# A change to a kernel

A Trainium2 kernel in Tile. Each change is traced through the code before it is run; then its result is given, and at the end why.

## The inputs

From the reference program:

~~~python
D_MODEL = 1024
BATCH = 1
SEQ = 1024
DEPTH = 1
SB_HEADS = 8
SB_HEAD_DIM = 64
SB_WIDTH = SB_HEADS * SB_HEAD_DIM
Q_BLOCK = 128
HG_HEADS = 4
HG_KEY_DIM = 128
HG_VAL_DIM = 128
HG_KEY_WIDTH = HG_HEADS * HG_KEY_DIM
HG_WIDTH = HG_HEADS * HG_VAL_DIM
HG_CHUNK = 64
MIX_WIDTH = SB_WIDTH + HG_WIDTH
FFN_HIDDEN = -(-8 * D_MODEL // (3 * 256)) * 256
IN_SIZES = (SB_WIDTH, SB_WIDTH, SB_WIDTH, HG_KEY_WIDTH, HG_KEY_WIDTH,
            HG_WIDTH, HG_WIDTH, D_MODEL, D_MODEL)
IN_WIDTH = sum(IN_SIZES)
EPS = 1e-6
kernel_name = "stickbreaking_hgrn2_gated_hybrid_block"
_drawn_inputs = setup_inputs
def setup_inputs(seed: int = 0) -> dict:
    key = jax.random.key(seed)
    ks = jax.random.split(key, 13)
    n = jax.random.normal
    f32 = jnp.float32
    return {
        "x": n(ks[0], (BATCH, SEQ, D_MODEL), f32),
        "norm1_g": 1.0 + 0.02 * n(ks[1], (DEPTH, D_MODEL), f32),
        "w_in": n(ks[2], (DEPTH, D_MODEL, IN_WIDTH), f32) * D_MODEL ** -0.5,
        "q_norm_g": 1.0 + 0.02 * n(ks[3], (DEPTH, SB_HEAD_DIM), f32),
        "k_norm_g": 1.0 + 0.02 * n(ks[4], (DEPTH, SB_HEAD_DIM), f32),
        "lb_table": 0.5 * n(ks[5], (DEPTH + 1, HG_KEY_WIDTH), f32),
        "hg_norm_g": 1.0 + 0.02 * n(ks[6], (DEPTH, HG_VAL_DIM), f32),
        "w_branch": n(ks[7], (DEPTH, MIX_WIDTH, D_MODEL), f32) * SB_WIDTH ** -0.5,
        "w_out": n(ks[8], (DEPTH, D_MODEL, D_MODEL), f32) * D_MODEL ** -0.5,
        "norm2_g": 1.0 + 0.02 * n(ks[9], (DEPTH, D_MODEL), f32),
        "w_ffn_gate": n(ks[10], (DEPTH, D_MODEL, FFN_HIDDEN), f32) * D_MODEL ** -0.5,
        "w_ffn_up": n(ks[11], (DEPTH, D_MODEL, FFN_HIDDEN), f32) * D_MODEL ** -0.5,
        "w_ffn_down": n(ks[12], (DEPTH, FFN_HIDDEN, D_MODEL), f32) * FFN_HIDDEN ** -0.5,
    }
def setup_inputs(seed=0):
    import zlib
    import numpy as np
    out = dict(_drawn_inputs(seed))
    spreads = {}
    factors = {'norm1_g': 3.997,
     'q_norm_g': 23.23,
     'k_norm_g': 32.13,
     'lb_table': 2.899,
     'hg_norm_g': 8.0,
     'norm2_g': 12.999}
    for name, (base, spread) in spreads.items():
        noise = np.random.default_rng([zlib.crc32(name.encode()), seed]).standard_normal(out[name].shape)
        drawn = base * np.exp(spread * noise) if base else spread * noise
        out[name] = __import__('jax').numpy.asarray(drawn.astype(out[name].dtype))
    for name, factor in factors.items():
        out[name] = (out[name] * factor).astype(out[name].dtype)
    return out
~~~

## The kernel

This version passes the check below. Parts that the changes do not touch are left out, as marked.

~~~python
from contextlib import ExitStack
import concourse.bass as bass
import concourse.tile as tile
from concourse import mybir
from concourse._compat import with_exitstack
from concourse.masks import make_identity
F32 = mybir.dt.float32
F32R = mybir.dt.float32r
I8 = mybir.dt.int8
U8 = mybir.dt.uint8
AF = mybir.ActivationFunctionType
ALU = mybir.AluOpType
PSUM = bass.MemoryType.PSUM
DRAM = bass.MemoryType.DRAM
P = 128
S = 1024
D = 1024
KT = D // P
HALF = 512
NFT = 22
NP = NFT // 2
EPS = 1e-6
NEG = -float(2.0**100)
LEVELS = [64, 32, 16, 8, 4, 2, 1]
GROUP = 3
ORDER = [1, 6, 2, 5, 7, 4, 3]
NGATE = 10
NT = 9
NA = 8
V_N1, V_N2, V_Q, V_K, V_HG, V_LB = 0, 8, 16, 17, 18, 19
V_W = 27
@with_exitstack
def hybrid_block(ctx: ExitStack, tc, xT, wi, wb, wo, wg, wu, wd, vec, outT):
    nc = tc.nc
    nc.scalar.preload_act_table_set("natural_log_exp_and_others")
    const = ctx.enter_context(tc.tile_pool(name="const", bufs=1))
    wpool = ctx.enter_context(tc.tile_pool(name="wpool", bufs=4))
    psum_st = ExitStack()
    psum = psum_st.enter_context(tc.tile_pool(name="psum", bufs=2, space=PSUM))
    dpool = ctx.enter_context(tc.tile_pool(name="dpool", bufs=1, space=DRAM))
    def bank(tag, bufs):
        return psum.tile([P, 512], F32, tag=tag, bufs=bufs, name=tag)
    def pj():
        return bank("pj", 2)
    def pz():
        return bank("z", 3)
    def pm():
        return bank("ms", 3)
    vt = const.tile([P, V_W], F32, name="vt")
    nc.sync.dma_start(vt, vec)
    def load_w(src, pool=None):
        t = (pool or wpool).tile([P, 1024], F32, tag="w", bufs=2, name="w32")
        nc.sync.dma_start(t, src)
        return t
    def split(src, pool=None, hi_eng="act", tags=("oh", "ol")):
        pool = pool or wpool
        hi = pool.tile([P, 512], F32R, tag=tags[0], name=tags[0])
        lo = pool.tile([P, 512], F32R, tag=tags[1], name=tags[1])
        if hi_eng == "pool":
            nc.gpsimd.tensor_scalar(hi, src, 1.0, 0.0, op0=ALU.mult, op1=ALU.add)
        else:
            nc.scalar.copy(hi, src)
        nc.vector.tensor_tensor(lo, src, hi.bitcast(F32), op=ALU.subtract)
        return hi, lo
    def get_w(src, hi_eng="act"):
        t = load_w(src)
        return [split(t[:, 512 * i:512 * i + 512], hi_eng=hi_eng) for i in range(2)]
    c1 = ExitStack()
    const1 = c1.enter_context(tc.tile_pool(name="const1", bufs=1, side="right"))
    ident = const1.tile([P, P], F32, name="ident")
    make_identity(nc, ident)
    ident_r = const1.tile([P, P], F32R, name="ident_r")
    nc.vector.tensor_copy(ident_r, ident)
    ones_r = const.tile([P, P], F32R, name="ones_r")
    bones_r = const1.tile([P, P], F32R, name="bones_r")
    mask_r = const1.tile([P, P], F32R, name="mask_r")
    eps_t = const.tile([P, 1], F32, name="eps_t")
    one_t = const.tile([P, 1], F32, name="one_t")
    qg = const.tile([P, 1], F32, name="qg")
    lb = const.tile([P, 4], F32, name="lb")
    omlb = const.tile([P, 4], F32, name="omlb")
    nomlb = const.tile([P, 4], F32, name="nomlb")
    lvl_mask = []
    nc.vector.memset(eps_t, EPS)
    nc.vector.memset(one_t, 1.0)
    with tc.tile_pool(name="setup", bufs=1) as sp:
        t = sp.tile([P, P], F32, tag="t", name="t")
        nc.vector.memset(t, 1.0)
        nc.vector.tensor_copy(ones_r, t)
        t2 = sp.tile([P, P], F32, tag="t2", name="t2")
        nc.vector.memset(t2, 0.0)
        nc.vector.memset(t2[0:64, 0:64], 1.0)
        nc.vector.memset(t2[64:128, 64:128], 1.0)
        nc.vector.tensor_copy(bones_r, t2)
        t3 = sp.tile([P, P], F32, tag="t3", name="t3")
        nc.gpsimd.memset(t3, NEG)
        nc.gpsimd.affine_select(
            out=t3, in_=t3, pattern=[[1, P]], compare_op=ALU.is_ge, fill=0.0,
            base=0, channel_multiplier=-1)
        nc.vector.tensor_copy(mask_r, t3)
        for m in LEVELS:
            mk = const1.tile([P, 4, 64 // m, m], I8, name=f"mk{m}")
            nc.gpsimd.memset(mk, 1.0)
            nc.gpsimd.affine_select(
                out=mk, in_=mk, pattern=[[0, 4], [-2 * m, 64 // m], [0, m]],
                compare_op=ALU.is_ge, fill=0.0, base=0, channel_multiplier=1)
            nc.gpsimd.affine_select(
                out=mk, in_=mk, pattern=[[0, 4], [2 * m, 64 // m], [0, m]],
                compare_op=ALU.is_ge, fill=0.0, base=m - 1, channel_multiplier=-1)
            lvl_mask.append(mk.bitcast(U8))
        nc.vector.tensor_scalar(qg, vt[:, V_Q:V_Q + 1], 0.125, None, op0=ALU.mult)
        l0, l1 = vt[:, V_LB:V_LB + 4], vt[:, V_LB + 4:V_LB + 8]
        mx = sp.tile([P, 4], F32, tag="mx", name="mx")
        e0 = sp.tile([P, 4], F32, tag="e0", name="e0")
        e1 = sp.tile([P, 4], F32, tag="e1", name="e1")
# ... lines 116 to 122 left out
        nc.vector.tensor_tensor(lb, e0, e1, op=ALU.mult)
        nc.vector.tensor_scalar(omlb, lb, -1.0, 1.0, op0=ALU.mult, op1=ALU.add)
        nc.vector.tensor_scalar(nomlb, omlb, -1.0, None, op0=ALU.mult)
    def hs(h):
        return slice(h * HALF, (h + 1) * HALF)
    def mm3(out, w, kts, a, h, first=True, last=True):
        n = len(kts)
        for i, (kw, ka) in enumerate(kts):
            hi, lo = w[kw // 4]
            ws = slice(kw % 4 * P, (kw % 4 + 1) * P)
            nc.tensor.matmul(out, hi[:, ws], a[ka][0][:, hs(h)], start=first and i == 0, stop=False)
            nc.tensor.matmul(out, hi[:, ws], a[ka][1][:, hs(h)], start=False, stop=False)
            nc.tensor.matmul(out, lo[:, ws], a[ka][0][:, hs(h)], start=False,
                             stop=last and i == n - 1)
    full = [(k, k) for k in range(KT)]
    def rstd_of(dst, ss, n):
        nc.scalar.activation(dst, ss, AF.Ln, bias=eps_t, scale=1.0 / n)
        nc.scalar.activation(dst, dst, AF.Exp, scale=-0.5)
    def block_norm(src, gcol, dst, tmp):
        for h in range(2):
            ss = pm()
            for k in range(KT):
                sq = tmp.tile([P, HALF], F32, tag="sq", name="sq")
                sh = tmp.tile([P, HALF], F32R, tag="sqh", name="sqh")
                sl = tmp.tile([P, HALF], F32R, tag="sql", name="sql")
                nc.scalar.activation(sq, src[k][:, hs(h)], AF.Square)
                nc.gpsimd.tensor_scalar(sh, sq, 1.0, 0.0, op0=ALU.mult, op1=ALU.add)
                nc.vector.tensor_tensor(sl, sq, sh.bitcast(F32), op=ALU.subtract)
                nc.tensor.matmul(ss, ones_r, sh, start=k == 0, stop=False)
                nc.tensor.matmul(ss, ones_r, sl, start=False, stop=k == KT - 1)
            r = tmp.tile([P, HALF], F32, tag="rs", name="rs")
            rstd_of(r, ss, D)
            for k in range(KT):
                y = tmp.tile([P, HALF], F32, tag="sq", name="y")
                nc.vector.scalar_tensor_tensor(
                    y, src[k][:, hs(h)], vt[:, gcol + k:gcol + k + 1], r,
                    op0=ALU.mult, op1=ALU.mult)
                hi, lo = dst[k]
                nc.scalar.copy(hi[:, hs(h)], y)
                nc.vector.tensor_tensor(lo[:, hs(h)], y, hi[:, hs(h)].bitcast(F32),
                                        op=ALU.subtract)
    def a_set(pool):
        return [(pool.tile([P, S], F32R, name=f"ah{k}"), pool.tile([P, S], F32R, name=f"al{k}"))
                for k in range(KT)]
    o_d = [dpool.tile([P, S], F32, name=f"o_d{i}") for i in range(KT)]
    sig_d = [dpool.tile([P, S], F32, name=f"sig_d{i}") for i in range(2 * KT)]
    act_d = [dpool.tile([P, 4 * HALF], F32, name=f"act_d{i}") for i in range(NP)]
    h_d = [dpool.tile([P, S], F32, name=f"h_d{i}") for i in range(KT)]
    xst = ExitStack()
    xn = a_set(xst.enter_context(tc.tile_pool(name="xnp", bufs=1)))
    with tc.tile_pool(name="prep", bufs=1) as pp, tc.tile_pool(name="prept", bufs=3) as pt:
        x32 = [pp.tile([P, S], F32, name=f"x32_{k}") for k in range(KT)]
        for h in range(2):
            for k in range(KT):
                nc.sync.dma_start(x32[k][:, hs(h)], xT[k][:, hs(h)])
        block_norm(x32, V_N1, xn, pt)
    with ExitStack() as st1:
        stk = st1.enter_context(tc.tile_pool(name="stk", bufs=1))
        att = st1.enter_context(tc.tile_pool(name="att", bufs=3))
        hgp = st1.enter_context(tc.tile_pool(name="hgp", bufs=1))
        def sigmoid_parts(x, tmp, tag):
            a = tmp(tag)
            nc.scalar.activation(a, x, AF.Abs)
            nc.scalar.activation(a, a, AF.Exp, scale=-1.0)
            nc.scalar.activation(a, a, AF.Ln, bias=one_t)
            nc.vector.scalar_tensor_tensor(a, x, 0.0, a, op0=ALU.min, op1=ALU.subtract)
            nc.scalar.activation(a, a, AF.Exp)
            return a
        def proj(col):
            w = get_w(wi[col], "pool")
            for h in range(2):
                ps = pj()
                mm3(ps, w, full, xn, h)
                yield h, ps
        def att_in(j, out):
            nat = {}
            for nm, col, g in (("q", j, qg), ("k", 4 + j, vt[:, V_K:V_K + 1])):
                hi = stk.tile([P, S], F32R, tag="h" + nm, name="nat_hi")
                lo = stk.tile([P, S], F32R, tag="l" + nm, name="nat_lo")
                nat[nm] = (hi, lo)
                for h, ps in proj(col):
                    x = att.tile([P, HALF], F32, tag="aa", bufs=NA, name="qx")
                    nc.scalar.copy(x, ps)
                    sq = att.tile([P, HALF], F32, tag="aa", bufs=NA, name="qsq")
                    nc.scalar.activation(sq, x, AF.Square)
                    sh = att.tile([P, HALF], F32R, tag="th", bufs=2, name="qsh")
                    sl = att.tile([P, HALF], F32R, tag="tl", bufs=2, name="qsl")
                    nc.gpsimd.tensor_scalar(sh, sq, 1.0, 0.0, op0=ALU.mult, op1=ALU.add)
                    nc.vector.tensor_tensor(sl, sq, sh.bitcast(F32), op=ALU.subtract)
                    ss = pm()
                    nc.tensor.matmul(ss, bones_r, sh, start=True, stop=False)
                    nc.tensor.matmul(ss, bones_r, sl, start=False, stop=True)
                    rstd_of(sq, ss, 64)
                    nc.vector.scalar_tensor_tensor(x, x, g, sq, op0=ALU.mult, op1=ALU.mult)
                    nc.scalar.copy(hi[:, hs(h)], x)
                    nc.vector.tensor_tensor(lo[:, hs(h)], x, hi[:, hs(h)].bitcast(F32),
                                            op=ALU.subtract)
                    yield
            vx = stk.tile([P, S], F32, tag="vx", name="vx")
            for h, ps in proj(8 + j):
                nc.scalar.copy(vx[:, hs(h)], ps)
                yield
            out["nat"], out["vx"] = nat, vx
        def att_stack(data):
            nat = data["nat"]
            qs = [stk.tile([P, S], F32R, tag=f"qs{e}", name=f"qs{e}") for e in range(2)]
            ks = [[stk.tile([P, S], F32R, tag=f"ks{e}{i}", name=f"ks{e}{i}")
                   for i in range(2)] for e in range(2)]
            for e in range(2):
                for i in range(2):
                    nc.sync.dma_start(qs[e][64 * i:64 * i + 64].bitcast(F32),
                                      nat["q"][i][64 * e:64 * e + 64].bitcast(F32))
                for i in range(2):
                    for d in range(2):
                        nc.sync.dma_start(ks[e][i][64 * d:64 * d + 64].bitcast(F32),
                                          nat["k"][i][64 * e:64 * e + 64].bitcast(F32))
            vx = data["vx"]
            vv = stk.tile([P, 8, 4, 64], F32R, tag="vv", name="vv")
# ... lines 241 to 251 left out
        def attention(j, data):
            qs, ks, vv = data["qs"], data["ks"], data["vv"]
            for sb in range(4):
                ot = att.tile([P, 256], F32, tag="ot", bufs=2, name="ot")
                for e in range(2):
                    wt = {}
                    for tb in (2 * sb, 2 * sb + 1):
# ... lines 259 to 261 left out
                        for c0, c1 in spans:
# ... lines 263 to 271 left out
                            a = att.tile([P, 512], F32, tag="aa", bufs=NA, name="aa")[:, :w]
# ... lines 273 to 276 left out
                            c = att.tile([P, 512], F32, tag="aa", bufs=NA, name="cc")[:, :w]
# ... lines 278 to 282 left out
                            y = att.tile([P, 512], F32, tag="ww", bufs=5, name="ww")[:, :w]
# ... lines 284 to 288 left out
                    for p in range(sb + 1):
# ... lines 290 to 299 left out
                        th = att.tile([P, 512], F32R, tag="th", bufs=2, name="th")
                        tl = att.tile([P, 512], F32R, tag="tl", bufs=2, name="tl")
# ... lines 302 to 313 left out
                    tmp = att.tile([P, 256], F32, tag="pvt", bufs=1, name="pvt")
# ... lines 315 to 318 left out
        def tl(tag, shape=(P, HALF), dt=F32, bufs=1):
            if tuple(shape) == (P, HALF) and tag[0] != "x":
                return hgp.tile(list(shape), dt, tag="t", bufs=NT, name=tag)
            return hgp.tile(list(shape), dt, tag=tag, bufs=bufs, name=tag)
        def hg_in(hd, xs, names):
            for nm in names:
                for h, ps in proj({"q": 12, "f": 16, "i": 20, "g": 24}[nm] + hd):
                    x = tl("x" + nm, bufs=2)
                    nc.scalar.copy(x, ps)
                    xs[nm, h] = x
                    yield
        def hgrn(hd, xs):
# ... lines 331 to 333 left out
            for h in range(2):
# ... lines 335 to 439 left out
                yield step
        def gate(i, tmp):
            for h, ps in proj(28 + i):
                x = tmp("xf", bufs=2)
                nc.scalar.copy(x, ps)
                s = sigmoid_parts(x, tmp, "sg")
                nc.sync.dma_start(sig_d[i][:, hs(h)], s)
                yield
        def chain(gens, n):
            for g in gens:
                for _ in g:
                    yield 1.0 / n
        def run(gens):
            prog = [0.0] * len(gens)
            live = set(range(len(gens)))
            while live:
                i = min(live, key=lambda k: prog[k])
                try:
                    prog[i] += next(gens[i])
                except StopIteration:
                    live.discard(i)
# ... lines 461 to 475 left out
    op_ = st2.enter_context(tc.tile_pool(name="opool", bufs=1, side="right", reuse_waits="tile"))
    mt = st2.enter_context(tc.tile_pool(name="mt", bufs=2, side="right", reuse_waits="tile"))
    oo = []
    for k in range(KT):
        t = mt.tile([P, S], F32, tag="ld", bufs=2, name="o32")
        nc.sync.dma_start(t, o_d[k])
        hi = op_.tile([P, S], F32R, name=f"oh{k}")
        lo = op_.tile([P, S], F32R, name=f"ol{k}")
        nc.scalar.copy(hi, t)
        nc.vector.tensor_tensor(lo, t, hi.bitcast(F32), op=ALU.subtract)
        oo.append((hi, lo))
    for i in range(NGATE, 2 * KT):
        for _ in gate(i, lambda t, bufs=2: mt.tile([P, HALF], F32, tag=t, bufs=2, name=t)):
# ... lines 489 to 491 left out
    mx = a_set(mst.enter_context(tc.tile_pool(name="mxp", bufs=1, reuse_waits="tile")))
    for i in range(KT):
        w = get_w(wb[i])
        s0 = mt.tile([P, S], F32, tag="s0", bufs=1, name="s0")
        s1 = mt.tile([P, S], F32, tag="s1", bufs=1, name="s1")
        nc.sync.dma_start(s0, sig_d[i])
        nc.sync.dma_start(s1, sig_d[KT + i])
        for h in range(2):
            y0, y1 = pj(), pz()
            mm3(y0, w, full[:4], oo, h)
            mm3(y1, w, full[4:], oo, h)
            t0 = mt.tile([P, HALF], F32, tag="t0", name="t0")
            t1 = mt.tile([P, HALF], F32, tag="t1", name="t1")
            nc.vector.tensor_tensor(t0, y0, s0[:, hs(h)], op=ALU.mult)
            nc.vector.tensor_tensor(t1, y1, s1[:, hs(h)], op=ALU.mult)
            nc.vector.tensor_tensor(t0, t0, t1, op=ALU.add)
            nc.scalar.copy(mx[i][0][:, hs(h)], t0)
            nc.vector.tensor_tensor(mx[i][1][:, hs(h)], t0, mx[i][0][:, hs(h)].bitcast(F32),
                                    op=ALU.subtract)
    st2.close()
    fst = ExitStack()
    fpool = fst.enter_context(tc.tile_pool(name="fpool", bufs=1, side="right", reuse_waits="tile"))
    fop = {p: [None] * 4 for p in ORDER}
    rr = [fpool.tile([P, HALF], F32, name=f"rr{h}") for h in range(2)]
    def b_ops(blk, make):
        b11, b12, b21, b22 = blk
        make(1, b11)
        make(2, b21)
        make(3, b22)
        nc.vector.tensor_tensor(b22, b22, b12, op=ALU.subtract)
        make(7, b22)
        nc.vector.tensor_tensor(b12, b12, b11, op=ALU.subtract)
        make(5, b12)
        nc.gpsimd.tensor_tensor(b11, b22, b11, op=ALU.add)
        make(6, b11)
        nc.gpsimd.tensor_tensor(b21, b21, b11, op=ALU.subtract)
        make(4, b21)
    with tc.tile_pool(name="wot", bufs=4, reuse_waits="tile") as ot_:
        ss = [pm(), pm()]
        for i in range(4):
            blk = {}
            for e in range(2):
                k = i + 4 * e
                w = get_w(wo[k])
                for h in range(2):
                    xx = ot_.tile([P, HALF], F32, tag="xx", bufs=3, name="xx")
                    nc.sync.dma_start(xx, xT[k][:, hs(h)])
                    ps = pj()
                    mm3(ps, w, full, mx, h)
                    nc.vector.tensor_tensor(xx, ps, xx, op=ALU.add)
                    nc.sync.dma_start(h_d[k][:, hs(h)], xx)
                    y = ot_.tile([P, HALF], F32, tag="yy", name="yy")
                    nc.gpsimd.tensor_scalar(y, xx, vt[:, V_N2 + k:V_N2 + k + 1], None,
                                            op0=ALU.mult)
                    blk[e, h] = y
                    sq = ot_.tile([P, HALF], F32, tag="xx", bufs=3, name="sq")
                    nc.scalar.activation(sq, xx, AF.Square)
                    sh, sl = split(sq)
                    nc.tensor.matmul(ss[h], ones_r, sh, start=i == 0 and e == 0, stop=False)
                    nc.tensor.matmul(ss[h], ones_r, sl, start=False, stop=i == 3 and e == 1)
            def make(p, src):
                hi = fpool.tile([P, HALF], F32R, name=f"fh{p}_{i}")
                lo = fpool.tile([P, HALF], F32R, name=f"fl{p}_{i}")
                nc.scalar.copy(hi, src)
                nc.vector.tensor_tensor(lo, src, hi.bitcast(F32), op=ALU.subtract)
                fop[p][i] = (hi, lo)
            b_ops((blk[0, 0], blk[0, 1], blk[1, 0], blk[1, 1]), make)
        for h in range(2):
            rstd_of(rr[h], ss[h], D)
    mst.close()
    psum_st.close()
    psum2 = ctx.enter_context(tc.tile_pool(name="psum2", bufs=8, space=PSUM, reuse_waits="tile"))
    def fb():
        return psum2.tile([P, 512], F32, tag="f", name="f")
    def a_ops(pool, a11, a12, a21, a22):
        ops = {1: split(a11, pool)}
        s2 = pool.tile([P, 512], F32, tag="s2", bufs=2, name="s2")
        nc.gpsimd.tensor_tensor(a21, a11, a21, op=ALU.subtract)
        nc.gpsimd.tensor_tensor(s2, a22, a21, op=ALU.subtract)
        ops[6] = split(s2, pool)
        ops[2] = split(a12, pool)
        nc.gpsimd.tensor_tensor(a11, s2, a11, op=ALU.add)
        ops[5] = split(a11, pool)
        ops[7] = split(a21, pool)
        ops[4] = split(a22, pool)
        nc.gpsimd.tensor_tensor(a12, a12, s2, op=ALU.subtract)
        ops[3] = split(a12, pool)
        return ops
    def prod(out, a, bl, start):
        n = len(bl)
        for k in range(n):
            ws = slice(k * P, (k + 1) * P)
            nc.tensor.matmul(out, a[0][:, ws], bl[k][0], start=start and k == 0, stop=False, skip_group_check=True)
            nc.tensor.matmul(out, a[0][:, ws], bl[k][1], start=False, stop=False, skip_group_check=True)
            nc.tensor.matmul(out, a[1][:, ws], bl[k][0], start=False, stop=k == n - 1, skip_group_check=True)
    with ExitStack() as sta:
        wA = sta.enter_context(tc.tile_pool(name="wA", bufs=4, reuse_waits="tile"))
        fa = sta.enter_context(tc.tile_pool(name="fa", bufs=2, reuse_waits="tile"))
        def winograd(pool, src, p, c):
            ta, tb = load_w(src[p], pool), load_w(src[p + NP], pool)
            a = a_ops(pool, ta[:, :512], ta[:, 512:], tb[:, :512], tb[:, 512:])
            x, y, z = fb(), fb(), fb()
            p1 = fa.tile([P, HALF], F32, tag="p1", name="p1")
            prod(x, a[1], fop[1], True)
            nc.scalar.copy(p1, x)
            prod(y, a[6], fop[6], True)
            nc.vector.tensor_tensor(c[:, 1], y, p1, op=ALU.add)
            prod(x, a[2], fop[2], False)
            prod(z, a[5], fop[5], True)
            prod(y, a[7], fop[7], False)
            nc.vector.tensor_tensor(c[:, 3], y, p1, op=ALU.add)
            nc.vector.tensor_tensor(c[:, 3], z, c[:, 3], op=ALU.add)
            prod(y, a[4], fop[4], False)
            nc.vector.tensor_tensor(c[:, 2], y, p1, op=ALU.add)
            prod(z, a[3], fop[3], False)
            nc.vector.tensor_tensor(c[:, 1], z, c[:, 1], op=ALU.add)
            return x
        for p in range(NP):
            g = fa.tile([P, 4, HALF], F32, tag="g", name="g")
            x = winograd(wpool, wg, p, g)
            nc.vector.tensor_tensor(g[:, 0], x, rr[0], op=ALU.mult)
            for b in range(1, 4):
                nc.gpsimd.tensor_tensor(g[:, b], g[:, b], rr[b % 2], op=ALU.mult)
            nc.scalar.activation(g, g, AF.Silu)
            for b in range(4):
                nc.gpsimd.tensor_tensor(g[:, b], g[:, b], rr[b % 2], op=ALU.mult)
            c = fa.tile([P, 4, HALF], F32, tag="c", name="c")
            x = winograd(wA, wu, p, c)
            nc.vector.tensor_tensor(c[:, 0], x, g[:, 0], op=ALU.mult)
            for b in range(1, 4):
                nc.vector.tensor_tensor(c[:, b], c[:, b], g[:, b], op=ALU.mult)
            nc.sync.dma_start(act_d[p], c.rearrange("p b t -> p (b t)"))
    fst.close()
    wB = ctx.enter_context(tc.tile_pool(name="wB", bufs=3 * GROUP, reuse_waits="tile"))
    fB = ctx.enter_context(tc.tile_pool(name="fB", bufs=1, reuse_waits="tile"))
    hb = [fB.tile([P, S], F32, name=f"hb{k}") for k in range(KT)]
    acc1 = [fB.tile([P, HALF], F32, name=f"acc{d}") for d in range(4)]
    for g0 in range(0, NP, GROUP):
        ps_ = list(range(g0, min(g0 + GROUP, NP)))
        A, B = {o: {} for o in ORDER}, {o: {} for o in ORDER}
        raw = {}
        for p in ps_:
            ta = wB.tile([P, 1024], F32, tag="w", bufs=2 * GROUP + 2, name="w32")
            tb = wB.tile([P, 1024], F32, tag="w", bufs=2 * GROUP + 2, name="w32")
            nc.sync.dma_start(ta, wd[p])
            nc.sync.dma_start(tb, wd[p + NP])
            c = fB.tile([P, 4, HALF], F32, tag="c", bufs=GROUP + 1, name="c")
            nc.sync.dma_start(c.rearrange("p b t -> p (b t)"), act_d[p])
            raw[p] = (ta, tb, c)
        if g0 == 0:
            for k in range(KT):
                nc.sync.dma_start(hb[k], h_d[k])
        s2 = {}
        for o in ORDER:
            for p in ps_:
                ta, tb, c = raw[p]
                a11, a21, a12, a22 = ta[:, :512], ta[:, 512:], tb[:, :512], tb[:, 512:]
                b11, b12, b21, b22 = (c[:, b] for b in range(4))
                if o == 1:
                    asrc, bsrc = a11, b11
                elif o == 6:
                    s2[p] = wB.tile([P, 512], F32, tag="s2", bufs=GROUP, name="s2")
                    t3 = wB.tile([P, 512], F32, tag="t3", bufs=GROUP, name="t3")
# ... lines 655 to 680 left out
        last = ps_[-1] == NP - 1
        X, Y, Z = {}, {}, {}
        def step(o, bank, start):
            for d in range(4):
                if start:
                    bank[d] = fb()
                for p in ps_:
                    hi, lo = A[o][p]
                    ws = slice(d * P, (d + 1) * P)
                    bh, bl = B[o][p]
                    nc.tensor.matmul(bank[d], hi[:, ws], bh, start=start and p == ps_[0],
                                     stop=False, skip_group_check=True)
                    nc.tensor.matmul(bank[d], hi[:, ws], bl, start=False, stop=False, skip_group_check=True)
                    nc.tensor.matmul(bank[d], lo[:, ws], bh, start=False,
                                     stop=p == ps_[-1], skip_group_check=True)
        def add(dst, src):
            nc.vector.tensor_tensor(dst, src, dst, op=ALU.add)
        step(1, X, True)
        for d in range(4):
            if g0 == 0:
                nc.vector.tensor_copy(acc1[d], X[d])
            else:
                add(acc1[d], X[d])
        if last:
            for d in range(4):
                for k, h in ((d, 1), (d + 4, 0), (d + 4, 1)):
                    nc.gpsimd.tensor_tensor(hb[k][:, hs(h)], hb[k][:, hs(h)], acc1[d], op=ALU.add)
        step(6, Y, True)
        for d in range(4):
            add(hb[d][:, hs(1)], Y[d])
        step(2, X, False)
        for d in range(4):
            add(hb[d][:, hs(0)], X[d])
            if last:
                nc.sync.dma_start(outT[d][:, hs(0)], hb[d][:, hs(0)])
        step(5, Z, True)
        for d in range(4):
            add(hb[d + 4][:, hs(1)], Z[d])
        step(7, Y, False)
        for d in range(4):
            add(hb[d + 4][:, hs(1)], Y[d])
            if last:
                nc.sync.dma_start(outT[d + 4][:, hs(1)], hb[d + 4][:, hs(1)])
        step(4, Y, False)
        for d in range(4):
            add(hb[d + 4][:, hs(0)], Y[d])
            if last:
                nc.sync.dma_start(outT[d + 4][:, hs(0)], hb[d + 4][:, hs(0)])
        step(3, Z, False)
        for d in range(4):
            add(hb[d][:, hs(1)], Z[d])
            if last:
                nc.sync.dma_start(outT[d][:, hs(1)], hb[d][:, hs(1)])
def _layout(inputs):
    import numpy as np
    def tiles(w):
        w = np.asarray(w)[0]
        k, n = w.shape
        return np.ascontiguousarray(
            w.reshape(k // P, P, n // P, P).transpose(2, 1, 0, 3)).reshape(n // P, P, k)
    g = {k: np.asarray(v) for k, v in inputs.items()}
    col = lambda v: np.ascontiguousarray(v.reshape(-1, P).T)
    vec = np.concatenate([
        col(g["norm1_g"][0]), col(g["norm2_g"][0]),
        np.concatenate([g["q_norm_g"][0]] * 2)[:, None],
        np.concatenate([g["k_norm_g"][0]] * 2)[:, None],
        g["hg_norm_g"][0][:, None], col(g["lb_table"][0]), col(g["lb_table"][1])], axis=1)
    return {
        "xT": np.ascontiguousarray(g["x"][0].T).reshape(KT, P, S),
        "wi": tiles(g["w_in"]), "wb": tiles(g["w_branch"]), "wo": tiles(g["w_out"]),
        "wg": tiles(g["w_ffn_gate"]), "wu": tiles(g["w_ffn_up"]),
        "wd": np.ascontiguousarray(g["w_ffn_down"][0]).reshape(NFT, P, D),
        "vec": np.ascontiguousarray(vec),
    }
def build(arrays):
    import concourse.bacc as bacc
    nc = bacc.Bacc("TRN2", target_bir_lowering=False, num_devices=1,
                   dynamic_dma_scratch_size=1024)
    args = [nc.dram_tensor(k, v.shape, F32, kind="ExternalInput").ap() for k, v in arrays.items()]
    args.append(nc.dram_tensor("outT", (KT, P, S), F32, kind="ExternalOutput").ap())
    with tile.TileContext(nc) as tc:
        hybrid_block(tc, *args)
    return nc
def kernel(**inputs):
    import numpy as np
    from concourse.bass_utils import run_bass_kernel_spmd
    arrays = _layout(inputs)
    nc = build(arrays)
    r = run_bass_kernel_spmd(nc, [arrays], core_ids=[0])
    out = np.asarray(r.results[0]["outT"]).reshape(D, S)
    return np.ascontiguousarray(out.T).reshape(1, S, D)
~~~

## The check

Each version is built for the chip and then run in the instruction-level simulator with its race detector on. The run must end, and the outputs must be finite and agree with the reference within bounds. A version can fail by a data race, a semaphore race, a deadlock, NaN or inf, wrong values, a read of memory that it has not written, or a refusal by the build. The simulator fills memory that was never written with NaN and refuses most reads of bytes that still belong to an earlier tile. Tile gives a tile its slot at its first write; tiles of one tag take their slots in the order in which the code first writes them, while other ready work may be reordered; a deadlock over slots is found when the kernel is built. The race detector takes semaphore waits and drains, with what follows from them, as order. Queue order serves between TensorE's matmuls and transposes, except in the row-tile case below; on another engine it does not order a compute instruction's write after an earlier compute instruction's read, whatever the distance. It also counts as data races, when nothing orders them, two engines on one PSUM bank and 32-partition quadrant, reads included; two matmuls from different row tiles of one tiling mode into one bank and quadrant; and two Pool instructions in which different Q7 cores both read or both write the same 16 partitions, the cores being counted from each operand's start partition. A wait on an engine's compute instruction covers its earlier compute instructions. Most reads of SBUF or PSUM bytes last written under another tensor's name are refused, padding included.

## Change 1, to the kernel above

~~~diff
--- before.py
+++ after.py
@@ -68,7 +68,6 @@
     c1 = ExitStack()
     const1 = c1.enter_context(tc.tile_pool(name="const1", bufs=1, side="right"))
     ident = const1.tile([P, P], F32, name="ident")
-    make_identity(nc, ident)
     ident_r = const1.tile([P, P], F32R, name="ident_r")
     nc.vector.tensor_copy(ident_r, ident)
     ones_r = const.tile([P, P], F32R, name="ones_r")
@@ -83,16 +82,15 @@
     lvl_mask = []
     nc.vector.memset(eps_t, EPS)
     nc.vector.memset(one_t, 1.0)
-    with tc.tile_pool(name="setup", bufs=1) as sp:
-        t = sp.tile([P, P], F32, tag="t", name="t")
-        nc.vector.memset(t, 1.0)
-        nc.vector.tensor_copy(ones_r, t)
+    def setup(sp):
+        make_identity(nc, ident)
+        nc.vector.tensor_copy(ident_r, ident)
         t2 = sp.tile([P, P], F32, tag="t2", name="t2")
         nc.vector.memset(t2, 0.0)
         nc.vector.memset(t2[0:64, 0:64], 1.0)
         nc.vector.memset(t2[64:128, 64:128], 1.0)
         nc.vector.tensor_copy(bones_r, t2)
-        t3 = sp.tile([P, P], F32, tag="t3", name="t3")
+        t3 = sp.tile([P, P], F32, tag="t2", name="t3")
         nc.gpsimd.memset(t3, NEG)
         nc.gpsimd.affine_select(
             out=t3, in_=t3, pattern=[[1, P]], compare_op=ALU.is_ge, fill=0.0,
@@ -138,29 +136,6 @@
     def rstd_of(dst, ss, n):
         nc.scalar.activation(dst, ss, AF.Ln, bias=eps_t, scale=1.0 / n)
         nc.scalar.activation(dst, dst, AF.Exp, scale=-0.5)
-    def block_norm(src, gcol, dst, tmp):
-        for h in range(2):
-            ss = pm()
-            for k in range(KT):
-                sq = tmp.tile([P, HALF], F32, tag="sq", name="sq")
-                sh = tmp.tile([P, HALF], F32R, tag="sqh", name="sqh")
-                sl = tmp.tile([P, HALF], F32R, tag="sql", name="sql")
-                nc.scalar.activation(sq, src[k][:, hs(h)], AF.Square)
-                nc.gpsimd.tensor_scalar(sh, sq, 1.0, 0.0, op0=ALU.mult, op1=ALU.add)
-                nc.vector.tensor_tensor(sl, sq, sh.bitcast(F32), op=ALU.subtract)
-                nc.tensor.matmul(ss, ones_r, sh, start=k == 0, stop=False)
-                nc.tensor.matmul(ss, ones_r, sl, start=False, stop=k == KT - 1)
-            r = tmp.tile([P, HALF], F32, tag="rs", name="rs")
-            rstd_of(r, ss, D)
-            for k in range(KT):
-                y = tmp.tile([P, HALF], F32, tag="sq", name="y")
-                nc.vector.scalar_tensor_tensor(
-                    y, src[k][:, hs(h)], vt[:, gcol + k:gcol + k + 1], r,
-                    op0=ALU.mult, op1=ALU.mult)
-                hi, lo = dst[k]
-                nc.scalar.copy(hi[:, hs(h)], y)
-                nc.vector.tensor_tensor(lo[:, hs(h)], y, hi[:, hs(h)].bitcast(F32),
-                                        op=ALU.subtract)
     def a_set(pool):
         return [(pool.tile([P, S], F32R, name=f"ah{k}"), pool.tile([P, S], F32R, name=f"al{k}"))
                 for k in range(KT)]
@@ -170,16 +145,52 @@
     h_d = [dpool.tile([P, S], F32, name=f"h_d{i}") for i in range(KT)]
     xst = ExitStack()
     xn = a_set(xst.enter_context(tc.tile_pool(name="xnp", bufs=1)))
-    with tc.tile_pool(name="prep", bufs=1) as pp, tc.tile_pool(name="prept", bufs=3) as pt:
-        x32 = [pp.tile([P, S], F32, name=f"x32_{k}") for k in range(KT)]
-        for h in range(2):
-            for k in range(KT):
-                nc.sync.dma_start(x32[k][:, hs(h)], xT[k][:, hs(h)])
-        block_norm(x32, V_N1, xn, pt)
+    wfirst = []
+    pre = ExitStack()
+    pp = pre.enter_context(tc.tile_pool(name="prep", bufs=1))
+    pt = pre.enter_context(tc.tile_pool(name="prept", bufs=3))
+    ones = pp.tile([P, P], F32, name="ones")
+    nc.vector.memset(ones, 1.0)
+    nc.vector.tensor_copy(ones_r, ones)
+    x32 = [pp.tile([P, S], F32, name=f"x32_{k}") for k in range(KT)]
+    for h in range(2):
+        for k in range(KT):
+            nc.sync.dma_start(x32[k][:, hs(h)], xT[k][:, hs(h)])
+        if h == 0:
+            raw = [load_w(wi[c]) for c in (0, 4)]
+    for h in range(2):
+        acc = pt.tile([P, HALF], F32, tag="acc", name="acc")
+        for k in range(KT):
+            if k == 0:
+                nc.scalar.activation(acc, x32[k][:, hs(h)], AF.Square)
+            else:
+                sq = pt.tile([P, HALF], F32, tag="sq", name="sq")
+                nc.scalar.activation(sq, x32[k][:, hs(h)], AF.Square)
+                nc.vector.tensor_tensor(acc, acc, sq, op=ALU.add)
+        ss = pm()
+        nc.tensor.matmul(ss, ones, acc, start=True, stop=True)
+        rstd_of(acc, ss, D)
+        if h == 0:
+            for t in raw:
+                wfirst.append([split(t[:, 512 * i:512 * i + 512], hi_eng="pool") for i in range(2)])
+        for k in range(KT):
+            y = pt.tile([P, HALF], F32, tag="sq", name="y")
+            g = vt[:, V_N1 + k:V_N1 + k + 1]
+            if k in (2, 5, 7):
+                nc.gpsimd.tensor_scalar(y, x32[k][:, hs(h)], g, None, op0=ALU.mult)
+                nc.gpsimd.tensor_tensor(y, y, acc, op=ALU.mult)
+            else:
+                nc.vector.scalar_tensor_tensor(y, x32[k][:, hs(h)], g, acc, op0=ALU.mult,
+                                               op1=ALU.mult)
+            hi, lo = xn[k]
+            nc.scalar.copy(hi[:, hs(h)], y)
+            nc.vector.tensor_tensor(lo[:, hs(h)], y, hi[:, hs(h)].bitcast(F32), op=ALU.subtract)
+    setup(pp)
+    pre.close()
     with ExitStack() as st1:
-        stk = st1.enter_context(tc.tile_pool(name="stk", bufs=1))
-        att = st1.enter_context(tc.tile_pool(name="att", bufs=3))
-        hgp = st1.enter_context(tc.tile_pool(name="hgp", bufs=1))
+        stk = st1.enter_context(tc.tile_pool(name="stk", bufs=1, reuse_waits="tile"))
+        att = st1.enter_context(tc.tile_pool(name="att", bufs=3, reuse_waits="tile"))
+        hgp = st1.enter_context(tc.tile_pool(name="hgp", bufs=1, reuse_waits="tile"))
         def sigmoid_parts(x, tmp, tag):
             a = tmp(tag)
             nc.scalar.activation(a, x, AF.Abs)
@@ -194,30 +205,40 @@
                 ps = pj()
                 mm3(ps, w, full, xn, h)
                 yield h, ps
+        def qk_half(x, g, hi, lo, h):
+            sq = att.tile([P, HALF], F32, tag="aa", bufs=NA, name="qsq")
+            nc.scalar.activation(sq, x, AF.Square)
+            sh = att.tile([P, HALF], F32R, tag="th", bufs=2, name="qsh")
+            sl = att.tile([P, HALF], F32R, tag="tl", bufs=2, name="qsl")
+            nc.gpsimd.tensor_scalar(sh, sq, 1.0, 0.0, op0=ALU.mult, op1=ALU.add)
+            nc.vector.tensor_tensor(sl, sq, sh.bitcast(F32), op=ALU.subtract)
+            ss = pm()
+            nc.tensor.matmul(ss, bones_r, sh, start=True, stop=False)
+            nc.tensor.matmul(ss, bones_r, sl, start=False, stop=True)
+            rstd_of(sq, ss, 64)
+            nc.vector.scalar_tensor_tensor(x, x, g, sq, op0=ALU.mult, op1=ALU.mult)
+            nc.scalar.copy(hi[:, hs(h)], x)
+            nc.vector.tensor_tensor(lo[:, hs(h)], x, hi[:, hs(h)].bitcast(F32), op=ALU.subtract)
         def att_in(j, out):
-            nat = {}
-            for nm, col, g in (("q", j, qg), ("k", 4 + j, vt[:, V_K:V_K + 1])):
-                hi = stk.tile([P, S], F32R, tag="h" + nm, name="nat_hi")
-                lo = stk.tile([P, S], F32R, tag="l" + nm, name="nat_lo")
-                nat[nm] = (hi, lo)
-                for h, ps in proj(col):
-                    x = att.tile([P, HALF], F32, tag="aa", bufs=NA, name="qx")
-                    nc.scalar.copy(x, ps)
-                    sq = att.tile([P, HALF], F32, tag="aa", bufs=NA, name="qsq")
-                    nc.scalar.activation(sq, x, AF.Square)
-                    sh = att.tile([P, HALF], F32R, tag="th", bufs=2, name="qsh")
-                    sl = att.tile([P, HALF], F32R, tag="tl", bufs=2, name="qsl")
-                    nc.gpsimd.tensor_scalar(sh, sq, 1.0, 0.0, op0=ALU.mult, op1=ALU.add)
-                    nc.vector.tensor_tensor(sl, sq, sh.bitcast(F32), op=ALU.subtract)
-                    ss = pm()
-                    nc.tensor.matmul(ss, bones_r, sh, start=True, stop=False)
-                    nc.tensor.matmul(ss, bones_r, sl, start=False, stop=True)
-                    rstd_of(sq, ss, 64)
-                    nc.vector.scalar_tensor_tensor(x, x, g, sq, op0=ALU.mult, op1=ALU.mult)
-                    nc.scalar.copy(hi[:, hs(h)], x)
-                    nc.vector.tensor_tensor(lo[:, hs(h)], x, hi[:, hs(h)].bitcast(F32),
-                                            op=ALU.subtract)
-                    yield
+            nat, gain = {}, {"q": qg, "k": vt[:, V_K:V_K + 1]}
+            for nm in "qk":
+                nat[nm] = (stk.tile([P, S], F32R, tag="h" + nm, name="nat_hi"),
+                           stk.tile([P, S], F32R, tag="l" + nm, name="nat_lo"))
+            if j == 0:
+                order = [(nm, h) for h in range(2) for nm in "qk"]
+                ws = dict(zip("qk", wfirst))
+            else:
+                order = [(nm, h) for nm in "qk" for h in range(2)]
+                ws = {}
+            for nm, h in order:
+                if nm not in ws:
+                    ws[nm] = get_w(wi[j if nm == "q" else 4 + j], "pool")
+                ps = pj()
+                mm3(ps, ws[nm], full, xn, h)
+                x = att.tile([P, HALF], F32, tag="aa", bufs=NA, name="qx")
+                nc.scalar.copy(x, ps)
+                qk_half(x, gain[nm], nat[nm][0], nat[nm][1], h)
+                yield
             vx = stk.tile([P, S], F32, tag="vx", name="vx")
             for h, ps in proj(8 + j):
                 nc.scalar.copy(vx[:, hs(h)], ps)
@@ -513,6 +534,8 @@
     fpool = fst.enter_context(tc.tile_pool(name="fpool", bufs=1, side="right", reuse_waits="tile"))
     fop = {p: [None] * 4 for p in ORDER}
     rr = [fpool.tile([P, HALF], F32, name=f"rr{h}") for h in range(2)]
+    def ft(dt, name):
+        return fpool.tile([P, HALF], dt, tag="f", bufs=56, name=name)
     def b_ops(blk, make):
         b11, b12, b21, b22 = blk
         make(1, b11)
@@ -530,28 +553,31 @@
         ss = [pm(), pm()]
         for i in range(4):
             blk = {}
+            def tmp(name):
+                if i < 3:
+                    return ft(F32, name)
+                return ot_.tile([P, HALF], F32, tag="x", bufs=7, name=name)
             for e in range(2):
                 k = i + 4 * e
                 w = get_w(wo[k])
                 for h in range(2):
-                    xx = ot_.tile([P, HALF], F32, tag="xx", bufs=3, name="xx")
+                    xx = tmp("xx")
                     nc.sync.dma_start(xx, xT[k][:, hs(h)])
                     ps = pj()
                     mm3(ps, w, full, mx, h)
                     nc.vector.tensor_tensor(xx, ps, xx, op=ALU.add)
                     nc.sync.dma_start(h_d[k][:, hs(h)], xx)
-                    y = ot_.tile([P, HALF], F32, tag="yy", name="yy")
+                    y = tmp("yy")
                     nc.gpsimd.tensor_scalar(y, xx, vt[:, V_N2 + k:V_N2 + k + 1], None,
                                             op0=ALU.mult)
                     blk[e, h] = y
-                    sq = ot_.tile([P, HALF], F32, tag="xx", bufs=3, name="sq")
+                    sq = tmp("sq")
                     nc.scalar.activation(sq, xx, AF.Square)
                     sh, sl = split(sq)
                     nc.tensor.matmul(ss[h], ones_r, sh, start=i == 0 and e == 0, stop=False)
                     nc.tensor.matmul(ss[h], ones_r, sl, start=False, stop=i == 3 and e == 1)
             def make(p, src):
-                hi = fpool.tile([P, HALF], F32R, name=f"fh{p}_{i}")
-                lo = fpool.tile([P, HALF], F32R, name=f"fl{p}_{i}")
+                hi, lo = ft(F32R, "fh"), ft(F32R, "fl")
                 nc.scalar.copy(hi, src)
                 nc.vector.tensor_tensor(lo, src, hi.bitcast(F32), op=ALU.subtract)
                 fop[p][i] = (hi, lo)
@@ -585,11 +611,12 @@
             nc.tensor.matmul(out, a[0][:, ws], bl[k][1], start=False, stop=False, skip_group_check=True)
             nc.tensor.matmul(out, a[1][:, ws], bl[k][0], start=False, stop=k == n - 1, skip_group_check=True)
     with ExitStack() as sta:
-        wA = sta.enter_context(tc.tile_pool(name="wA", bufs=4, reuse_waits="tile"))
+        wA = sta.enter_context(tc.tile_pool(name="wA", bufs=6, reuse_waits="tile"))
         fa = sta.enter_context(tc.tile_pool(name="fa", bufs=2, reuse_waits="tile"))
-        def winograd(pool, src, p, c):
+        def left(pool, src, p):
             ta, tb = load_w(src[p], pool), load_w(src[p + NP], pool)
-            a = a_ops(pool, ta[:, :512], ta[:, 512:], tb[:, :512], tb[:, 512:])
+            return a_ops(pool, ta[:, :512], ta[:, 512:], tb[:, :512], tb[:, 512:])
+        def winograd(a, c):
             x, y, z = fb(), fb(), fb()
             p1 = fa.tile([P, HALF], F32, tag="p1", name="p1")
             prod(x, a[1], fop[1], True)
@@ -606,17 +633,22 @@
             prod(z, a[3], fop[3], False)
             nc.vector.tensor_tensor(c[:, 1], z, c[:, 1], op=ALU.add)
             return x
+        ag = left(wpool, wg, 0)
         for p in range(NP):
-            g = fa.tile([P, 4, HALF], F32, tag="g", name="g")
-            x = winograd(wpool, wg, p, g)
+            g = fa.tile([P, 4, HALF], F32, tag="g", bufs=1, name="g")
+            au = left(wA, wu, p)
+            x = winograd(ag, g)
             nc.vector.tensor_tensor(g[:, 0], x, rr[0], op=ALU.mult)
             for b in range(1, 4):
                 nc.gpsimd.tensor_tensor(g[:, b], g[:, b], rr[b % 2], op=ALU.mult)
-            nc.scalar.activation(g, g, AF.Silu)
+            for b in range(4):
+                nc.scalar.activation(g[:, b], g[:, b], AF.Silu)
             for b in range(4):
                 nc.gpsimd.tensor_tensor(g[:, b], g[:, b], rr[b % 2], op=ALU.mult)
-            c = fa.tile([P, 4, HALF], F32, tag="c", name="c")
-            x = winograd(wA, wu, p, c)
+            c = fa.tile([P, 4, HALF], F32, tag="c", bufs=1, name="c")
+            if p + 1 < NP:
+                ag = left(wpool, wg, p + 1)
+            x = winograd(au, c)
             nc.vector.tensor_tensor(c[:, 0], x, g[:, 0], op=ALU.mult)
             for b in range(1, 4):
                 nc.vector.tensor_tensor(c[:, b], c[:, b], g[:, b], op=ALU.mult)
@@ -626,8 +658,7 @@
     fB = ctx.enter_context(tc.tile_pool(name="fB", bufs=1, reuse_waits="tile"))
     hb = [fB.tile([P, S], F32, name=f"hb{k}") for k in range(KT)]
     acc1 = [fB.tile([P, HALF], F32, name=f"acc{d}") for d in range(4)]
-    for g0 in range(0, NP, GROUP):
-        ps_ = list(range(g0, min(g0 + GROUP, NP)))
+    for g0, ps_ in ((0, [0, 1]), (2, [2, 3, 4]), (5, [5, 6, 7]), (8, [8, 9, 10])):
         A, B = {o: {} for o in ORDER}, {o: {} for o in ORDER}
         raw = {}
         for p in ps_:
@@ -699,12 +730,11 @@
         for d in range(4):
             if g0 == 0:
                 nc.vector.tensor_copy(acc1[d], X[d])
+            elif not last:
+                add(acc1[d], X[d])
             else:
-                add(acc1[d], X[d])
-        if last:
-            for d in range(4):
                 for k, h in ((d, 1), (d + 4, 0), (d + 4, 1)):
-                    nc.gpsimd.tensor_tensor(hb[k][:, hs(h)], hb[k][:, hs(h)], acc1[d], op=ALU.add)
+                    add(hb[k][:, hs(h)], X[d])
         step(6, Y, True)
         for d in range(4):
             add(hb[d][:, hs(1)], Y[d])
@@ -731,6 +761,10 @@
             add(hb[d][:, hs(1)], Z[d])
             if last:
                 nc.sync.dma_start(outT[d][:, hs(1)], hb[d][:, hs(1)])
+        if g0 == 5:
+            for d in range(4):
+                for k, h in ((d, 1), (d + 4, 0), (d + 4, 1)):
+                    nc.gpsimd.tensor_tensor(hb[k][:, hs(h)], hb[k][:, hs(h)], acc1[d], op=ALU.add)
 def _layout(inputs):
     import numpy as np
     def tiles(w):
~~~

### Trace

1. Hunks in order.
- `make_identity(nc, ident)` is removed from the top. `nc.vector.tensor_copy(ident_r, ident)` stays there as a context line.
- The `setup` pool block becomes `def setup(sp)`, holding `make_identity` and a second copy into `ident_r`. Tile `t` goes, and `t3` joins tag "t2".
- `block_norm` is removed.
- The first norm is inlined. Names new in this hunk include `ones`, `acc`, `raw`, `wfirst`. There is one fp32 matmul into `pm()`, Pool multiplies for k in (2, 5, 7), then `setup(pp)`. The pools `stk`, `att`, `hgp` get `reuse_waits="tile"`.
- `qk_half` is factored out; `att_in` with j == 0 uses `wfirst` and interleaves q and k.
- `ft` is new: tag "f", 56 slots in `fpool`.
- The `xx`, `yy`, `sq` tiles come from `ft` (i < 3) or tag "x" with 7 slots; `make` uses `ft`.
- `wA` goes to 6 slots; `left` is split from `winograd`.
- `g` and `c` get one slot, Silu runs per block, `ag` is prefetched.
- Groups become [0,1], [2,3,4], [5,6,7], [8,9,10].
- The last group adds `X[d]` straight into `hb`; `acc1` is added to `hb` after group g0 == 5.

2. Who writes `ident` before its first read? After the first hunk the code runs:
`ident = const1.tile([P, P], F32, name="ident")`
`ident_r = const1.tile([P, P], F32R, name="ident_r")`
`nc.vector.tensor_copy(ident_r, ident)`
The only writer of `ident` is `make_identity(nc, ident)`, now inside `setup`. That function is called at `setup(pp)`, after the whole norm loop. In program order the first access of `ident` is therefore a VectorE read of 128 × 128 fp32, 512 bytes per partition. Dependencies follow the access history, so the later `make_identity` is a write after this read and is ordered behind it, not ahead. No schedule puts data into `ident` first. A tile gets its slot at its first write, and here a read precedes it. The copy reads bytes that nothing wrote under the name `ident`. The second copy in `setup` overwrites `ident_r` with good values, so the outputs would not carry the garbage, yet the read itself stands. This is a read of unwritten memory, among the first VectorE instructions of the kernel.

3. `ones_r` and the constants. `ones_r` is now written by `nc.vector.tensor_copy(ones_r, ones)` after `nc.vector.memset(ones, 1.0)`. The norm reads `ones`, `eps_t` and `vt`, all written earlier. `bones_r`, `mask_r`, `qg`, `lb` and the level masks are written in `setup(pp)`, which precedes `st1`, where they are first read outside `setup`. In tag "t2" with one slot, `t3` is first written after `nc.vector.tensor_copy(bones_r, t2)`, the last reader of `t2`, so the slot frees without a cycle.

4. New norm. For h = 0, k = 0 writes `acc` by Square, and k = 1..7 add `sq`. `nc.tensor.matmul(ss, ones, acc, start=True, stop=True)` has both operands fp32 and 512 columns, one bank. `rstd_of(acc, ss, D)` overwrites `acc` after the matmul, ordered through `ss`. The Pool path reads only SBUF (`x32`, `vt`, `acc`), with all operands starting at partition 0. The product x · g · rstd matches the old formula.

5. Slots of `wfirst`. `raw` takes both slots of tag "w" (bufs=2). The four `split` calls take four "oh" and four "ol" slots, exactly `bufs=4` of `wpool`. They are read by the four `mm3` calls in order (q,0), (k,0), (q,1), (k,1). The next `get_w`, in `proj(8 + j)`, waits for q's slots, freed after (q,1). Those matmuls need `pj()` slots that `nc.scalar.copy(x, ps)` frees, written earlier in code. How `att_in` is interleaved with other generators lies in left-out lines, as do att_stack, attention and hgrn; nothing is concluded from them.

6. Does tag "f" fit in 56 slots? Each i keeps 7 × 2 = 14 `fop` tiles, 56 in all after i = 3. Trip i = 0 uses 12 temporaries plus 14. Trip i = 2 starts with 28 held, and peaks at 28 + 12 + 14 = 54. Trip i = 3 starts with 42 held, takes temporaries from "x", and needs 14 more, 56, once the temporaries of i = 2 are released; their last readers are in `b_ops` of i = 2 or before it, earlier in code. The count closes exactly. In tag "x" the four `yy` stay live, and at the last (e, h) `xx` and `sq` bring it to 6 of 7. The size of "f" is 56 × 2 KiB, equal to the 56 named tiles it replaces.

7. FFN prefetch. `left(wpool, wg, 0)` makes 7 splits with 4 slots, before their readers are written. Splits 5 to 7 (ops 7, 4, 3) wait for `prod` of ops 1, 6, 2. `au = left(wA, wu, p)` then makes 7 splits with 6 slots before `winograd(ag, g)`. The question is whether evacuations on ScalarE and VectorE can be stuck behind waiting splits. `prod(x, a[1], ...)` and `prod(y, a[6], ...)` need only fresh banks. `prod(x, a[2], ...)` needs `nc.scalar.copy(p1, x)`, which is ready work that may be reordered ahead of waiting splits. The seventh `au` split waits for `prod(x, a[1])` of `winograd(au, c)`, which needs no later tile. `c` with one slot waits for the store to `act_d[p-1]`, earlier in code. No cycle shows in the printed lines. `wA` grows by 2 slots × 2 tags × 2 KiB = 8 KiB, while `g` and `c` shrink by 16 KiB.

8. Down projection sums. `last` holds for [8, 9, 10], since 10 == NP − 1. `acc1` is copied at g0 = 0 and added at g0 = 2 and 5. At the end of g0 = 5 it goes into three `hb` quarters. In the last group `X[d]` is added directly, before `step(2, X, False)` accumulates on; VectorE reads PSUM legally with one PSUM input. Every group's first product reaches the three quarters once, and groups hold at most GROUP = 3 items. The arithmetic is unchanged.

9. Weighing. Steps 3 to 8 close on printed lines. Step 2 holds on every schedule and comes first in the program: the leftover `nc.vector.tensor_copy(ident_r, ident)` reads `ident` before `make_identity` writes it. The builder could object to a read of a tile without a slot, but the printed lines show the fault as a read of unwritten memory. The forecast is a failure of that kind at this copy.

Verdict before the run: it reads memory that it has not written, or goes out of bounds (chance of passing: 10 in 100).

### Result

The version read memory that it had not written, or went out of bounds.

~~~text
RuntimeError: Attempt to read data for sbuf tensor ident_72 (id: 7) accessed memory that's uninitialized
~~~

## Trying a fix

Step 2 of the trace found this fault. The tensor `ident_72` of the message is the tile `ident`, read by the leftover `nc.vector.tensor_copy(ident_r, ident)` at the top before `setup(pp)` runs `make_identity`. The copy inside `setup` already fills `ident_r`, so only the early copy has to go.

~~~diff
--- before.py
+++ after.py
@@ -70,5 +70,4 @@
     ident = const1.tile([P, P], F32, name="ident")
     ident_r = const1.tile([P, P], F32R, name="ident_r")
-    nc.vector.tensor_copy(ident_r, ident)
     ones_r = const.tile([P, P], F32R, name="ones_r")
     bones_r = const1.tile([P, P], F32R, name="bones_r")
~~~

With the early copy gone, the first access of `ident` is the write in `make_identity`, and `setup` then writes `ident_r` before `st1` opens. No space is added. The risk lies in faults that the first one hid, such as a race in the pools with `reuse_waits="tile"` over `prep` and `prept`. The printed counts close, so a pass is more likely than not. Chance of passing: 77 in 100.

The patched version passed the check.

The pass confirms that the leftover copy was the fault. It does not prove each hunk of the change separately, and the patched version was not run on a chip. The patch cures the fault: the read of unwritten bytes is gone from the program. It adds no order and gives up no overlap and no part of the change. The printed lines show no second place to mend.

## Why change 1 failed

The rule comes from the check: a VectorE copy's read of memory that the kernel has not written fails, even when a later write replaces what the read produced. Before the change, `make_identity(nc, ident)`, two lines above the same copy, protected it.

By the code, only the checker objects: the second copy overwrites all of `ident_r` inside `setup(pp)`, before the `st1` block opens, so the stale bytes would likely reach no output on a chip (not run; the readers of `ident_r` are in left-out lines).

The trace in hindsight. The forecast was right, and step 2 decided it. The counts hold on recount: 28 + 12 + 14 = 54 and 42 + 14 = 56 slots in tag "f", 6 of 7 in tag "x", 8 KiB more in `wA` against 16 KiB less for `g` and `c`. The last sentence of step 8 is too strong: every term is still added once, but the fp32 sums are taken in another order and grouping, so the rounding may differ; the passing run stayed within the bounds of the check. The doubt in step 9 is settled: the build accepted the read and the simulator refused it. Step 5 left the interleaving to left-out lines, and step 7 leaned on reordering of ready work; the patched version keeps those lines, so neither deadlocks in the check. The trace named no second fault, and the run of the patched version showed none.

To carry over. When a change moves the initialisation of a constant tile into a function that is called later, list every reader of that tile, unchanged context lines included, and check that each comes after the new call site in program order.
